# A change to a kernel

A Trainium2 kernel in raw Bass. Each change is traced through the code before it is run; then its result is given, and at the end why.

## The inputs

From the reference program:

~~~python
D_MODEL = 1024
BATCH = 1
SEQ = 512
DEPTH = 2
HEAD_DIM = 64
N_HEADS = D_MODEL // HEAD_DIM
SB_HEADS = N_HEADS // 2
NSA_HEADS = N_HEADS - SB_HEADS
NSA_KV_GROUPS = 2
FOX_HEADS = N_HEADS
CMP_LEN = 32
CMP_STRIDE = 16
SEL_LEN = 64
SEL_TOP = 16
WINDOW = 512
N_BRANCH = 3
Q_BLOCK = 128
ROPE_THETA = 500000.0
ROT_DIM = HEAD_DIM // 4
D_FF = 256 * ((8 * D_MODEL // 3 + 255) // 256)
CONV_WIDTH = 3
NORM_EPS = 1e-6
N_EVEN = (DEPTH + 1) // 2
N_ODD = DEPTH // 2
SB_W = SB_HEADS * HEAD_DIM
NSA_QW = NSA_HEADS * HEAD_DIM
NSA_KVW = NSA_KV_GROUPS * HEAD_DIM
EVEN_SPLITS = (SB_W, SB_W, SB_W, NSA_QW) + (NSA_KVW,) * 6 + (NSA_HEADS * N_BRANCH,)
EVEN_IN = sum(EVEN_SPLITS)
FOX_W = FOX_HEADS * HEAD_DIM
ODD_SPLITS = (FOX_W, FOX_W, FOX_W, FOX_HEADS)
ODD_IN = sum(ODD_SPLITS)
DEPTH_2 = 1
CTX_LEN = 256
GRID_W = 64
NA_HEADS = 8
NA_WIDTH = NA_HEADS * HEAD_DIM
NA_WIN_ROWS = 8
NA_WIN_COLS = 16
GM_GROUPS = 8
GM_CHUNK = 128
GM_WIDTH = D_MODEL // 2
PEER_HEADS = 8
EPS = 1e-6
def setup_inputs(seed=0):
    out = dict(first_inputs(seed))
    for name, value in second_inputs(seed + 1).items():
        if name != "x":
            out[name + "_2"] = value
    return out
def setup_inputs(seed=0):
    import zlib
    import numpy as np
    out = dict(_drawn_inputs(seed))
    spreads = {}
    factors = {'attn_norm': 2.957,
     'ev_cmp_pos_k': 8.0,
     'ffn_conv_b': 3.838,
     'final_norm': 2.691,
     'ctx_2': 6.579,
     'c_ctx_2': 4.355,
     'ada_b_2': 3.747,
     'norm1_g_2': 8.0,
     'norm2_g_2': 192.842,
     'na_rpb_2': 200.0,
     'gm_ln_g_2': 64.0,
     'gm_bs_2': 34.594,
     'w_proj_a_2': 2.861,
     'final_g_2': 178.181}
    for name, (base, spread) in spreads.items():
        noise = np.random.default_rng([zlib.crc32(name.encode()), seed]).standard_normal(out[name].shape)
        drawn = base * np.exp(spread * noise) if base else spread * noise
        out[name] = jnp.asarray(drawn.astype(out[name].dtype))
    for name, factor in factors.items():
        out[name] = (out[name] * factor).astype(out[name].dtype)
    return out
~~~

## The kernel

This version passes the check below. Parts that the changes do not touch are left out, as marked.

~~~python
import itertools
from contextlib import ExitStack
import numpy as np
import concourse.bass as bass
from concourse import mybir
F32 = mybir.dt.float32
F32R = mybir.dt.float32r
U32 = mybir.dt.uint32
ALU = mybir.AluOpType
ACT = mybir.ActivationFunctionType
AX = mybir.AxisListType
P = 128
D = 1024
KT = D // P
# ... lines 15 to 28 left out
HK = 128
# ... lines 30 to 36 left out
G_TOK = 32
TD = T - P
G_BATCH = TD // G_TOK
PEER_GROUPS = 16
AHEAD = 6
FILLS = {n: a for a, n in enumerate((0, 2, 3, 5, 6, 8))}
SCALE = 0.125
# ... lines 44 to 67 left out
    def next(self, *event):
        self.n += self.step
        if event:
            self.marks[event] = self.n
        return self.sem, self.step
    def mark(self, *event):
        self.marks[event] = self.n
    def here(self):
        return self.sem, self.n
    def at(self, *event):
        return self.sem, self.known[event] if self.known else 1
class Bank:
    def __init__(self, table, signals):
        self.known, self.signals, self.marks = table.get("taken", {}), signals, {}
    def taken(self, u, signal):
        self.marks[u] = (signal.name, signal.n)
    def at(self, u):
        name, n = self.known.get(u, ("act_done", 1))
        return self.signals[name].sem, n
def program(nc, io, table):
    top = ExitStack()
    te, ve, sc, gp, sy = nc.tensor, nc.vector, nc.scalar, nc.gpsimd, nc.sync
# ... lines 90 to 95 left out
    w_hi_made, w_lo_made, w_used = signal("weights_hi"), signal("weights_lo"), signal("weights_used")
    bank_of = Bank(table, signals)
    def sb(stack, name, shape, dt=F32):
        return stack.enter_context(nc.sbuf_tensor(name, shape, dt))
    bank = [top.enter_context(nc.psum_tensor(f"bank{b}", [P, 512], F32)) for b in range(8)]
    lin = bank[0:2]
# ... lines 102 to 140 left out
    def fetch_weights(U):
        for u in U:
            src, s = units[u], raw_slot[u]
            if raw_before[u] is not None:
                sy.wait_ge(*w_lo_made.at(raw_before[u]))
            sy.dma_start(w_raw[s][:, 0:width(u)], io[src][fetched[src]]).then_inc(*w_in[s].next(u))
            fetched[src] += 1
    def take(n, fetch=True):
        a = taken_units[0]
        taken_units[0] += n
        U = list(range(a, a + n))
        if fetch:
            fetch_weights(U)
        return U
    def width(u):
        return FFH * P if units[u] == "w11" else D
    def split_hi(u):
        if u < n_units:
            s, n = u % 2, width(u)
            sc.wait_ge(*w_in[raw_slot[u]].at(u))
            if u >= 2:
                sc.wait_ge(*w_used.at(u - 2))
            sc.activation(w_hi[s][:, 0:n], w_raw[raw_slot[u]][:, 0:n], ACT.Copy).then_inc(*w_hi_made.next(u))
    def split_lo(u):
        if u < n_units:
            s, n = u % 2, width(u)
            ve.wait_ge(*w_hi_made.at(u))
            ve.tensor_tensor(w_lo[s][:, 0:n], w_raw[raw_slot[u]][:, 0:n], w_hi[s][:, 0:n], ALU.subtract).then_inc(*w_lo_made.next(u))
# ... lines 169 to 173 left out
    def unit(u, groups, ready=None):
        s = u % 2
        te.wait_ge(*w_hi_made.at(u))
        if u >= 2:
            te.wait_ge(*bank_of.at(u - 2))
        step = 0
        for low in (False, True):
            if low:
                te.wait_ge(*w_lo_made.at(u))
            for out, blocks in groups:
                for k, (w, hi, lo) in enumerate(blocks):
# ... lines 185 to 187 left out
                    for wt, moving in (((wl, hi),) if low else ((wh, hi), (wh, lo))):
                        m = te.matmul(out, wt, moving, start=(not low and k == 0 and moving is hi), stop=(low and k == len(blocks) - 1))
                        step += 1
                        if low and out is groups[-1][0] and k == len(blocks) - 1:
                            m.then_inc(*w_used.next(u))
                        if step % 3 == 0:
                            yield
    def run(steps, n=1 << 30):
        for _ in range(n):
            if next(steps, "ended") == "ended":
                break
# ... lines 199 to 209 left out
    def loaded(name):
        return signal(name, 16)
# ... lines 212 to 261 left out
    def rstd_scalar(name):
# ... lines 263 to 265 left out
        sc.activation(ny[:, :], t_bank[1][:, :], ACT.Copy).then_inc(*act.next(name, "rstd"))
# ... lines 267 to 350 left out
    def twin_norm(name, ctx_name, before, squares, cx, hc_hi, hc_lo):
# ... lines 352 to 379 left out
        def scalar():
# ... lines 381 to 385 left out
            sc.activation(ny[:, :], s_bank[1][:, :], ACT.Copy).then_inc(*act.next("final", "rstd"))
# ... lines 387 to 425 left out
    def out_scalar(name, U, then=None, gain=None):
# ... lines 427 to 433 left out
    def out_vector(name, U, then=None, gain=None, by=None, beside=None):
        for n, u in enumerate(U):
# ... lines 436 to 438 left out
            ve.wait_ge(*w_used.at(u))
            if by is None:
                ve.tensor_tensor(x[:, n, :], lin[u % 2][:, :], x[:, n, :], ALU.add).then_inc(*dve.next(name, "x", n))
            else:
                ve.scalar_tensor_tensor(x[:, n, :], lin[u % 2][:, :], by(n), x[:, n, :], ALU.mult, ALU.add).then_inc(*dve.next(name, "x", n))
# ... lines 444 to 446 left out
    def out_proj(name, before, hi, lo, then, gain=None, by=None):
        U = take(KT)
# ... lines 449 to 487 left out
    def nsa(norm_name, st, o_hi, o_lo):
        names = ("gates", "k_cmp", "v_cmp", "k_sel", "k_win", "v_sel", "v_win")
        U, UQ = dict(zip(names, take(7))), take(4)
# ... lines 491 to 590 left out
        def first_vector():
            def take_made(name):
                u = U[name]
                ve.wait_ge(*w_used.at(u))
                n = 24 if name == "gates" else P
                scaled(made[name][:, :], lin[u % 2][0:n, :], n).then_inc(*dve.next("made", name))
# ... lines 597 to 639 left out
            ve.wait_ge(*w_used.at(UQ[0]))
# ... lines 641 to 644 left out
        slots = 4 * TT * 3
# ... lines 646 to 700 left out
        def scalar():
            after(sc, "nsa projections")
            for g in range(slots + 3):
                m, b, p, i, w = place(g)
                if 2 <= g < slots + 2:
                    m2, b2, p2, i2, w2 = place(g - 2)
                    for hh in range(2):
# ... lines 708 to 711 left out
                        sc.activation(PT[hh][b2][0:n, 0:(w2 + P - 1) // P, :], t_bank[hh][0:n, 0:max(w2, P)].rearrange("p (j q) -> p j q", q=P),
                                      ACT.Copy).then_inc(*act.next("nsa moved", hh, g - 2))
# ... lines 714 to 721 left out
                if g >= 3 and (g - 3) % 12 == 11:
                    p2 = (g - 3) // 12
                    sc.wait_ge(*pe.at("nsa sums", 1, g - 3))
                    sc.activation(o_hi[:, 4 + p2, :], o_banks[p2 % 2][:, :], ACT.Copy).then_inc(*act.next("nsa out", p2))
        def vector():
            ve.wait_ge(*pool.at("masks"))
            for g in range(slots + 3):
# ... lines 729 to 751 left out
                if g < slots:
                    if p < 3 and g % 12 == 2:
                        split_lo(UQ[p + 1] + 1)
                    if p < 3 and g % 12 == 9:
                        ve.wait_ge(*w_used.at(UQ[p + 1]))
# ... lines 757 to 781 left out
    def pair_scalar(U, buffers, s, name, p):
# ... lines 783 to 789 left out
        turned(v[s][:, :, :], lin[U[2] % 2], TT).then_inc(*act.next(name, "ready", p))
        bank_of.taken(U[2], act)
    def pair_tensor(U, buffers, name, p):
# ... lines 793 to 796 left out
        turn(vT, lin[U[2] % 2], TT).then_inc(*pe.next(name, "v turned", p))
        yield
    def pair_vector(U, buffers, s, name, p, gain=None, flip=False):
        q, k, v, vT = buffers
        for n, dst in enumerate((q[s], k[s], vT)):
# ... lines 802 to 804 left out
            ve.wait_ge(*w_used.at(U[n]))
            to = dst[:, ::-1] if flip and n else dst[:, :]
            if n == 0 and gain is not None:
                ve.scalar_tensor_tensor(dst[:, :], lin[U[n] % 2][:, :], gain, ny[:, :], ALU.mult, ALU.mult).then_inc(*dve.next(name, "q", p))
            else:
                scaled(to, lin[U[n] % 2][:, :]).then_inc(*dve.next(name, "qkv"[n], p))
# ... lines 811 to 813 left out
    def stick(before, st, o_hi, o_lo):
        U = [take(3) for _ in range(4)]
# ... lines 816 to 828 left out
        def tensor():
            after(te, before)
            run(pair_tensor(U[0], buffers, "sb", 0))
            for m in range(steps + 2):
# ... lines 833 to 835 left out
                if i == 0:
                    more = pair_tensor(U[p + 1], buffers, "sb", p + 1) if p < 3 else iter(())
# ... lines 838 to 867 left out
        def scalar():
# ... lines 869 to 872 left out
            for m in range(steps + 2):
# ... lines 874 to 876 left out
                if i == 0:
                    more = pair_scalar(U[p + 1], buffers, (p + 1) % 2, "sb", p + 1) if p < 3 else iter(())
# ... lines 879 to 889 left out
                if m >= 2:
                    for hh in range(2):
                        sc.wait_ge(*pe.at("sb turned", hh, m - 2))
                        sc.activation(PT[hh][m % 2][:, 0:i2 + 1, :], t_bank[hh][:, 0:(i2 + 1) * P].rearrange("p (j q) -> p j q", q=P),
                                      ACT.Copy).then_inc(*act.next("sb moved", hh, m - 2))
# ... lines 895 to 906 left out
                if m >= 2 and i2 == TT - 1:
                    sc.wait_ge(*pe.at("sb sums", 1, m - 2))
                    sc.activation(o_hi[:, p2, :], o_banks[p2 % 2][:, :], ACT.Copy).then_inc(*act.next("sb out", p2))
        def vector():
# ... lines 911 to 915 left out
            for m in range(steps + 2):
# ... lines 917 to 919 left out
                if i == 0:
                    more = pair_vector(U[p + 1], buffers, (p + 1) % 2, "sb", p + 1, flip=True) if p < 3 else iter(())
# ... lines 922 to 952 left out
    def modulation(layer, before, st):
        RING = 4
# ... lines 955 to 995 left out
    def ffn(layer, norm_name, before, st, then, gain=None):
# ... lines 997 to 1015 left out
        def scalar():
            for half, (U, V) in enumerate(halves):
                for f in range(FFH):
# ... lines 1019 to 1033 left out
                    sc.activation(g_hi[:, f, :], gf[:, :], ACT.Copy).then_inc(*act.next(name, "g hi", half, f))
# ... lines 1035 to 1047 left out
        def vector():
            products = products_vector()
            for half, (U, V) in enumerate(halves):
                for f in range(FFH):
# ... lines 1052 to 1062 left out
                    ve.wait_ge(*w_used.at(ua))
                    ve.wait_ge(*dve.here())
                    scaled(a_in[:, 2:T + 2], lin[ua % 2][:, :]).then_inc(*dve.next(name, "a", half, f))
# ... lines 1066 to 1076 left out
                    ve.wait_ge(*w_used.at(ub))
                    scaled(bn[:, :], lin[ub % 2][:, :]).then_inc(*dve.next(name, "b", half, f))
# ... lines 1079 to 1109 left out
    def fox(norm_name, before, st, o_hi, o_lo):
        uf = take(1)[0]
        U = [take(3) for _ in range(8)]
# ... lines 1113 to 1131 left out
        def tensor():
# ... lines 1133 to 1136 left out
            turn(vT, lin[U[0][2] % 2], TT).then_inc(*pe.next("fx", "v turned", 0))
            for m in range(steps + 1):
                p, i = divmod(m, TT)
                kw = (i + 1) * P
                if i == 0:
                    more = pair_tensor(U[p + 1], buffers, "fx", p + 1) if p < 7 else iter(())
# ... lines 1143 to 1174 left out
        def scalar():
# ... lines 1176 to 1190 left out
            turned(v[0][:, :, :], lin[U[0][2] % 2], TT).then_inc(*act.next("fx", "ready", 0))
            bank_of.taken(U[0][2], act)
            for m in range(steps + 1):
                p, i = divmod(m, TT)
                kw = (i + 1) * P
                if i == 0:
                    more = pair_scalar(U[p + 1], buffers, (p + 1) % 2, "fx", p + 1) if p < 7 else iter(())
                if m:
                    p2, i2 = divmod(m - 1, TT)
                    for hh in range(2):
                        sc.wait_ge(*pe.at("fx turned", hh, m - 1))
                        sc.activation(PT[hh][(m - 1) % 2][:, 0:i2 + 1, :], t_bank[hh][:, 0:(i2 + 1) * P].rearrange("p (j q) -> p j q", q=P),
                                      ACT.Copy).then_inc(*act.next("fx moved", hh, m - 1))
# ... lines 1204 to 1211 left out
                if m and i == 0:
                    sc.wait_ge(*pe.at("fx sums", 1, m - 1))
                    sc.activation(o_hi[:, p2, :], o_banks[p2 % 2][:, :], ACT.Copy).then_inc(*act.next("fx out", p2))
        def vector():
# ... lines 1216 to 1220 left out
            ve.wait_ge(*w_used.at(uf))
            scaled(z[:, :], lin[uf % 2][:, :]).then_inc(*dve.next("fx f"))
            bank_of.taken(uf, dve)
            ve.wait_ge(*w_used.at(U[0][0]))
            ve.scalar_tensor_tensor(q[0][:, :], lin[U[0][0] % 2][:, :], -SCALE, ny[:, :], ALU.mult, ALU.mult).then_inc(*dve.next("fx", "q", 0))
# ... lines 1226 to 1237 left out
            ve.wait_ge(*w_used.at(U[0][1]))
            scaled(k[0][:, :], lin[U[0][1] % 2][:, :]).then_inc(*dve.next("fx", "k", 0))
            bank_of.taken(U[0][1], dve)
            split_lo(U[0][2] + 1)
            ve.wait_ge(*w_used.at(U[0][2]))
            scaled(vT[:, :], lin[U[0][2] % 2][:, :]).then_inc(*dve.next("fx", "v", 0))
# ... lines 1244 to 1246 left out
            for m in range(steps + 1):
                p, i = divmod(m, TT)
                kw = (i + 1) * P
                if i == 0:
                    more = pair_vector(U[p + 1], buffers, (p + 1) % 2, "fx", p + 1, -SCALE) if p < 7 else iter(())
# ... lines 1252 to 1286 left out
    def neighbour(norm_name, before, st, y_hi, y_lo, hc_hi, hc_lo):
        U = [take(3) for _ in range(4)]
# ... lines 1289 to 1308 left out
        def pair_tensor_ctx(p):
# ... lines 1310 to 1322 left out
            turn(vT, lin[U[p][2] % 2], TT).then_inc(*pe.next("na v turned", p))
# ... lines 1324 to 1326 left out
        def pair_scalar_ctx(p):
# ... lines 1328 to 1331 left out
            for n, dst in enumerate((q[s][:, :], k[s][:, local], vT[:, local])):
# ... lines 1333 to 1337 left out
                sc.wait_ge(*w_used.at(u))
                sc.activation(dst.rearrange("p (c r) -> p c r", c=DH), by_column(lin[u % 2][:, :]), ACT.Copy,
                              scale=1.0 if n else -SCALE).then_inc(*act.next("na", "qkv"[n], p))
                if n:
                    sc.activation((k[s] if n == 1 else vT)[:, NA_CTX:], x_bank[:, (n - 1) * CTX:n * CTX], ACT.Copy).then_inc(*act.next("na ctx", n, p))
# ... lines 1343 to 1346 left out
            turned(v[s][:, 0:TT, :], lin[U[p][2] % 2], TT).then_inc(*act.next())
# ... lines 1348 to 1356 left out
        def tensor():
            run(pair_tensor_ctx(0))
            for m in range(steps + 1):
                p, i = divmod(m, TT)
                if i == 0:
                    more = pair_tensor_ctx(p + 1) if p < 3 else iter(())
# ... lines 1363 to 1391 left out
        def scalar():
# ... lines 1393 to 1396 left out
            for m in range(steps + 1):
                p, i = divmod(m, TT)
                if i == 0:
                    more = pair_scalar_ctx(p + 1) if p < 3 else iter(())
# ... lines 1401 to 1415 left out
                if m and i == 0:
                    p2 = p - 1
                    sc.wait_ge(*pe.at("na sums", 1, m - 1))
                    sc.activation(y_hi[:, p2, :].rearrange("p (r c) -> p r c", c=DH), by_row(o_bank[:, :]), ACT.Copy).then_inc(*act.next("na out", p2))
        def vector():
            after(ve, before)
            run(pair_vector_ctx(0))
            for m in range(steps + 1):
                p, i = divmod(m, TT)
                if i == 0:
                    more = pair_vector_ctx(p + 1) if p < 3 else iter(())
# ... lines 1427 to 1469 left out
    def gating(before, st, y_hi, y_lo):
        V, U = take(CT), take(CT)
# ... lines 1472 to 1512 left out
        def scalar():
# ... lines 1514 to 1517 left out
            for k, u in enumerate(V):
                split_hi(u + 1)
                sc.wait_ge(*w_used.at(u))
                sc.activation(gv[:, k, :], lin[u % 2][:, :], ACT.Gelu_apprx_tanh).then_inc(*act.next("gv", k))
                bank_of.taken(u, act)
            def gelu_u(k):
                u = U[k]
                split_hi(u + 1)
                sc.wait_ge(*w_used.at(u))
                sc.activation(gu[:, k, :], lin[u % 2][:, :], ACT.Gelu_apprx_tanh).then_inc(*act.next("gu", k))
# ... lines 1528 to 1536 left out
            sc.wait_ge(*w_used.at(U[2]))
            sc.activation(gu[:, 2, :], lin[U[2] % 2][:, :], ACT.Gelu_apprx_tanh).then_inc(*act.next("gu", 2))
# ... lines 1539 to 1542 left out
            for n in range(TT):
                sc.wait_ge(*pe.at("gv turned", n))
                sc.activation(vn[:, n, :], t_bank[n % 2][:, :], ACT.Copy).then_inc(*act.next("vn", n))
            for k in range(CT):
                sc.wait_ge(*dve.at("gm mixed", k))
                sc.activation(y_hi[:, k, :], mix[k % 2][:, :], ACT.Copy).then_inc(*act.next("gm hi", k))
        def vector():
# ... lines 1550 to 1558 left out
            split_lo(U[1] + 1)
            split_lo(U[2] + 1)
# ... lines 1561 to 1566 left out
            split_lo(U[3] + 1)
# ... lines 1568 to 1582 left out
    def merge(before, st, a_hi, a_lo, b_hi, b_lo, m_hi, m_lo):
        U = [take(3) for _ in range(KT)]
# ... lines 1585 to 1587 left out
        def tensor():
            after(te, before)
            for n, (ua, ub, uc) in enumerate(U):
# ... lines 1591 to 1594 left out
                run(unit(uc, [(lin[uc % 2][:, :], [(k, a_hi[:, k, :], a_lo[:, k, :]) for k in range(CT)]),
                              (x_bank[:, :], [(CT + k, b_hi[:, k, :], b_lo[:, k, :]) for k in range(CT)])]))
        def scalar():
            after(sc, before)
            sc.preload_act_table_set("sigmoid_and_others")
            for n, (ua, ub, uc) in enumerate(U):
                for name, u, dst in (("ga", ua, ga), ("gb", ub, gb)):
                    split_hi(u + 1)
                    sc.wait_ge(*w_used.at(u))
                    if n:
                        sc.wait_ge(*dve.at("merged", n - 1))
                    sc.activation(dst[:, :], lin[u % 2][:, :], ACT.Sigmoid).then_inc(*act.next(name, n))
                    bank_of.taken(u, act)
                split_hi(uc + 1)
                sc.wait_ge(*dve.at("merged", n))
                sc.activation(m_hi[:, n, :], mm[:, :], ACT.Copy).then_inc(*act.next("m hi", n))
        def vector():
            after(ve, before)
            for n, (ua, ub, uc) in enumerate(U):
                for u in (ua, ub, uc):
                    split_lo(u + 1)
                ve.wait_ge(*w_used.at(uc))
                ve.wait_ge(*act.at("gb", n))
                ve.tensor_tensor(ga[:, :], lin[uc % 2][:, :], ga[:, :], ALU.mult).then_inc(*dve.next("merge a", n))
                bank_of.taken(uc, dve)
# ... lines 1620 to 1628 left out
    u_dram = nc.dram_tensor("hidden_ahead", (AHEAD * H8, P, TD), F32).ap()
    g_dram = nc.dram_tensor("expert_weights", (G_BATCH, P, HK, G_TOK), F32).ap()
    u_out = [signal(f"u_out{b}", 16) for b in range(2)]
    g_out = [signal(f"g_out{b}", 16) for b in range(2)]
    dense = slice(P, T)
    hd_blocks = [(k, h_hi[:, k, dense], h_lo[:, k, dense]) for k in range(KT)]
    def hd_unit(u):
        return unit(u, [(lin[u % 2][:, 0:TD], hd_blocks)])
    def ahead_scalar(U, stage, first):
        for n, u in enumerate(U, first):
            b = n % 2
            split_hi(u + 1)
            yield
            sc.wait_ge(*w_used.at(u))
            if n >= 2:
                sc.wait_ge(*u_out[b].at(n - 2))
            sc.activation(stage[b][:, :], lin[u % 2][:, 0:TD], ACT.Copy).then_inc(*act.next("ahead", n))
            bank_of.taken(u, act)
            sc.wait_ge(*act.here())
            sc.dma_start(u_dram[n], stage[b][:, :]).then_inc(*u_out[b].next(n))
# ... lines 1649 to 1662 left out
    def keys(before, st, vals, index, work):
        U = take(16)
# ... lines 1665 to 1667 left out
        keys_in = loaded("keys_in")
# ... lines 1669 to 1681 left out
        def scalar():
            after(sc, before)
            sc.dma_start(keysT[:, :, :], io["keys"]).then_inc(*keys_in.next("in"))
            for j in range(17):
                if j < 16:
                    u = U[j]
                    split_hi(u + 1)
                    sc.wait_ge(*w_used.at(u))
                    if j >= 2:
                        sc.wait_ge(*pe.at("key scores", j - 2))
                    sc.activation(qT[j % 2][:, :], lin[u % 2][:, :], ACT.Copy).then_inc(*act.next("query", j))
                    bank_of.taken(u, act)
                if j:
# ... lines 1695 to 1698 left out
                    sc.activation(ps[b][:, :, :], t_bank[b][:, :].rearrange("p (n k) -> p n k", n=TT), ACT.Copy).then_inc(*act.next("key scores", j - 1))
# ... lines 1700 to 1719 left out
    def combine(before, st, vals, index, work, stage, gT, iT, jT, less_g, less_i, own_h, own_g, own_e, first_rows):
        U = take(32)
# ... lines 1722 to 1736 left out
        slot16_in = loaded("slot16_in")
        def turn_res(i):
            te.wait_ge(*dve.at("slots", i))
            if i >= 2:
                te.wait_ge(*act.at("slots", i - 1))
            for n in range(3):
                m = te.transpose(t_bank[0][:, n * P:(n + 1) * P], res[i % 2][:, n, :], ident[:, :])
            m.then_inc(*pe.next("slots", i))
        def tensor():
            after(te, before)
            for n, u in enumerate(U):
                run(hd_unit(u))
# ... lines 1749 to 1757 left out
        def take_res(i):
            sc.wait_ge(*pe.at("slots", i))
            for n, dst, scale in ((0, gT, 1.0), (1, iT, 1.0), (2, jT, 1.0), (0, less_g, -1.0), (1, less_i, -1.0)):
                sc.activation(dst[:, (i - 1) * P:i * P], t_bank[0][:, n * P:(n + 1) * P], ACT.Copy, scale=scale).then_inc(*act.next("slots", i))
        def scalar():
# ... lines 1763 to 1765 left out
            more = ahead_scalar(U, stage, 0)
# ... lines 1767 to 1769 left out
            run(more, 14)
            sc.wait_ge(*pe.at("whole h"))
            for half in range(2):
                sc.activation(own_h[:, half * KT // 2:(half + 1) * KT // 2, :], o_banks[half][:, :].rearrange("p (k c) -> p k c", c=P), ACT.Copy).then_inc(*act.next("own h"))
            exp(0)
            run(more, 16)
            exp(1)
            run(more, 16)
            exp(2)
            run(more)
# ... lines 1780 to 1783 left out
        def vector():
# ... lines 1785 to 1787 left out
            def finish(i):
# ... lines 1789 to 1797 left out
                ve.tensor_reduce(r[:, 2, :], o3[1], AX.X, ALU.add).then_inc(*dve.next("slots", i))
                ve.wait_ge(*dve.here())
                if i == 0:
                    ve.scalar_tensor_tensor(own_f[:, :], r[:, 1, :], float(P), r[:, 2, :], ALU.mult, ALU.add).then_inc(*dve.next())
                    ve.wait_ge(*dve.here())
                    ve.tensor_copy(own_e[:, :], own_f[:, :]).then_inc(*dve.next("own e"))
                    ve.tensor_copy(own_g[:, :], r[:, 0, :]).then_inc(*dve.next("own g"))
                    ve.wait_ge(*dve.here())
            o3 = [o[:, :, :, :].rearrange("p h k a -> p (h k) a") for o in oh]
            for i in range(TT):
# ... lines 1808 to 1825 left out
                for n, (at, by) in enumerate(((32, -8.0), (48, -4.0), (64, -3.0))):
# ... lines 1827 to 1841 left out
                if i == 3:
                    ve.wait_ge(*pe.at("slots", 1))
# ... lines 1844 to 1862 left out
                        o = oh[1][:, heads, :, :]
                        gp.wait_ge(*dve.at("places", 1, i))
                        gp.tensor_tensor(o, o, idxf[:, heads, 1, :].unsqueeze(2).to_broadcast([P, 4, K16, K16]), ALU.mult).then_inc(*pool.next("picked", i))
        tensor()
        scalar()
        vector()
# ... lines 1869 to 1875 stand in the diff
        B = [sb(st, f"oneB{b}", [P, 4, P]) for b in range(HOLD)]
        G = [sb(st, f"G{b}", [P, HK, G_TOK]) for b in range(2)]
        away = [sb(st, f"away{b}", [P, P]) for b in range(2)]
        iota_in = loaded("iota_in")
        banks = s_bank + t_bank
        groups = TD // 4
# ... lines 1882 to 1889 stand in the diff
                if s >= 4:
                    te.wait_ge(*act.at("G", s - 4))
# ... lines 1892 to 1898 stand in the diff
            more = ahead_scalar(U, stage, 32)
            sc.wait_ge(*iota_in.at("in"))
            def last_one(s):
                if s < groups:
                    t = 4 * s + 3
                    if s >= HOLD:
# ... lines 1905 to 1907 left out
                    sc.activation(away[s % 2][:, :], iota[:, :], ACT.Abs, bias=less_i[:, t:t + 1]).then_inc(*act.next())
                    sc.wait_ge(*act.here())
                    sc.activation(A[s % HOLD][:, 3, :], away[s % 2][:, :], ACT.Relu, scale=less_g[:, t:t + 1],
                                  bias=gT[:, t:t + 1]).then_inc(*act.next("last one A", s))
            for s in range(3):
                last_one(s)
# ... lines 1914 to 1920 stand in the diff
                last_one(s + 3)
                sc.wait_ge(*pe.at("G", s))
                sc.activation(G[half][:, :, grp * 4:grp * 4 + 4], banks[s % 4][:, :].rearrange("p (t i) -> p i t", t=4),
                              ACT.Copy).then_inc(*act.next("G", s))
                if grp == G_TOK // 4 - 1:
                    sc.wait_ge(*act.here())
                    sc.dma_start(g_dram[batch], G[half][:, :, :]).then_inc(*g_out[half].next(batch))
            run(more)
        def vector():
            after(ve, before)
            ve.wait_ge(*iota_in.at("in"))
            for s in range(groups):
                if s >= HOLD:
                    ve.wait_ge(*pe.at("G", s - HOLD))
                for n in range(3):
                    t = 4 * s + n
                    ve.tensor_scalar(A[s % HOLD][:, n, :], iota[:, :], iT[:, t:t + 1], gT[:, t:t + 1], ALU.is_equal, ALU.mult).then_inc(*dve.next("one A", s))
                if s % 2 == 0:
                    ve.tensor_tensor(B[s % HOLD][:, :, :], iota[:, :].unsqueeze(1).to_broadcast([P, 4, P]),
# ... lines 1940 to 1947 stand in the diff
            gp.wait_ge(*iota_in.at("in"))
            for s in range(1, groups, 2):
                if s >= HOLD:
                    gp.wait_ge(*pe.at("G", s - HOLD))
                for n in range(4):
                    t = 4 * s + n
                    gp.tensor_scalar(B[s % HOLD][:, n, :], iota[:, :], jT[:, t:t + 1], None, ALU.is_equal).then_inc(*pool.next("one B", s))
        tensor()
        scalar()
# ... lines 1957 to 1962 stand in the diff
        n = 0
        for c in range(SLOTS // CHUNK + 1):
            for kind, chunk in (("u", c), ("v", c - 1)):
                if 0 <= chunk < SLOTS // CHUNK:
                    for slot in range(chunk * CHUNK, (chunk + 1) * CHUNK):
                        yield n, kind, slot
                        n += 1
    def fetch_row(ring, own_e, n, kind, slot):
        if n >= RING:
            gp.wait_ge(*dve.at("own row", n - RING))
        gp.indirect_dma_start(ring[n % RING][:, :], None, io["u_rows" if kind == "u" else "v_rows"],
                              bass.IndirectOffsetOnAxis(ap=own_e[:, slot:slot + 1], axis=0)).then_inc(*rows_in[n % RING].next(n))
    def first_rows(ring, own_e):
# ... lines 1976 to 1982 stand in the diff
            if n in FILLS:
                ahead.append(take(KT, False))
        Gin = sb(st, "Gin", [P, G_BATCH, H8, G_TOK])
        af = [hf[j][:, 0:TD] for j in range(2)]
        e_parts = [[sb(st, f"e_{n}{b}", [P, KT, TD], F32R) for n in ("hi", "lo")] for b in range(2)]
        quarters = [sb(st, f"ahead{s}", [P, 2, TD]) for s in range(2)]
        own_a = sb(st, "own_a", [P, SLOTS])
        own_w = sb(st, "own_w", [P, SLOTS])
        own_y = sums[:, :].rearrange("p (k c) -> p k c", c=P)
        g_in = [loaded(f"G_in{half}") for half in range(2)]
        quarter_in = [loaded(f"ahead_in{s}") for s in range(2)]
        fetches = 2 * SLOTS
        room, start = [], 5
        for n in range(len(whole)):
# ... lines 1997 to 2001 left out
        def fetch_g(g, half, last):
            if last is not None:
                sy.wait_ge(*dve.at("weighted", last, KT // 2 * half + KT // 2 - 1))
            i = slice(KT // 2 * half, KT // 2 * (half + 1))
            sy.dma_start(Gin[:, :, i, :].rearrange("p b i t -> p b (i t)"),
                         g_dram[:, :, g * H8 + i.start:g * H8 + i.stop, :].rearrange("b p i t -> p b (i t)")).then_inc(*g_in[half].next(g))
        def fetch_ahead(a, q):
            if a < AHEAD:
                if q >= 2:
                    sy.wait_ge(*act.at("gelu", a, 2 * q - 3))
                elif a:
                    sy.wait_ge(*act.at("gelu", a - 1, 2 * q + 5))
                at = a * KT + 2 * q
                sy.dma_start(quarters[q % 2][:, :, :], u_dram[at:at + 2, :, :].rearrange("u p t -> p u t")).then_inc(*quarter_in[q % 2].next(a, q))
        def out_units(V, g, hi, lo):
            blocks = [(k, hi[:, k, :], lo[:, k, :]) for k in range(KT)]
            for n, u in enumerate(V):
                run(unit(u, [(lin[u % 2][:, 0:TD], blocks)], (lambda k: dve.at("e", g, k)) if n == 0 else None))
                if g == PEER_GROUPS - 1 and n == 0:
                    te.wait_ge(*dve.at("own row", fetches - 1))
                    for k in range(KT):
                        m = te.transpose(s_bank[k // 4][:, k % 4 * P:(k % 4 + 1) * P], own_y[:, k, :], ident[:, :])
# ... lines 2024 to 2029 stand in the diff
                out_units(V, g, *e_parts[0])
                if n in FILLS:
                    out_units(ahead[FILLS[n]], FILLS[n], *e_parts[1])
        order = []
        def gelu(g, j, src):
# ... lines 2035 to 2038 left out
        def hidden_hi(g, j, hi):
            sc.wait_ge(*dve.at("weighted", g, j))
            sc.activation(hi[:, j, :], af[j % 2], ACT.Copy).then_inc(*act.next("e hi", g, j))
        def hidden_lo(g, j, hi, lo, own, n):
# ... lines 2043 to 2047 left out
            run(own, n)
            ve.wait_ge(*act.at("e hi", g, j))
            ve.tensor_tensor(lo[:, j, :], f, hi[:, j, :], ALU.subtract).then_inc(*dve.next("e", g, j))
        def fill_scalar(a, j):
            if j == 0 and a:
                sc.wait_ge(*w_used.at(ahead[a - 1][KT - 1]))
            if j % 2 == 0:
                sc.wait_ge(*quarter_in[j // 2 % 2].at(a, j // 2))
            gelu(a, j, quarters[j // 2 % 2][:, j % 2, :])
            hidden_hi(a, j, e_parts[1][0])
        def own_scalar():
            for n, kind, slot in own_rows():
                if kind == "u" and slot % CHUNK == CHUNK - 1:
                    now = slice(slot + 1 - CHUNK, slot + 1)
                    sc.wait_ge(*dve.at("own row", n))
                    sc.activation(own_w[:, now], own_a[:, now], ACT.Gelu_apprx_tanh).then_inc(*act.next("own gelu", slot))
                yield
        def own_vector():
            for n, kind, slot in own_rows():
                row = ring[n % RING][:, :].rearrange("p (k c) -> p k c", c=P)
                if kind == "v" and slot % CHUNK == 0:
                    now = slice(slot, slot + CHUNK)
                    ve.wait_ge(*act.at("own gelu", slot + CHUNK - 1))
                    ve.tensor_tensor(own_w[:, now], own_w[:, now], own_g[:, now], ALU.mult).then_inc(*dve.next())
                    ve.wait_ge(*dve.here())
                ve.wait_ge(*rows_in[n % RING].at(n))
                if kind == "u":
                    ve.scalar_tensor_tensor(row, row, 1.0, own_h[:, :, :], ALU.mult, ALU.mult,
                                            accum_out=own_a[:, slot:slot + 1]).then_inc(*dve.next("own row", n))
                elif slot == 0:
                    ve.tensor_scalar(own_y, row, own_w[:, 0:1], None, ALU.mult).then_inc(*dve.next("own row", n))
                else:
                    ve.wait_ge(*dve.at("own sum", slot - 1))
                    ve.scalar_tensor_tensor(own_y, row, own_w[:, slot:slot + 1], own_y, ALU.mult, ALU.add).then_inc(*dve.next("own row", n))
                if kind == "v":
                    dve.mark("own sum", slot)
                yield
# ... lines 2085 to 2090 stand in the diff
            def own_rows_done():
                run(own, used_by(done - 1) - used_by(done - 2))
            for i, (g, U, V) in enumerate(whole):
                for j, u in enumerate(U):
                    split_hi(u + 1)
                    sc.wait_ge(*w_used.at(u))
                    gelu(g, j, lin[u % 2][:, 0:TD])
                    bank_of.taken(u, act)
# ... lines 2099 to 2101 left out
                for n, u in enumerate(V):
                    split_hi(u + 1)
# ... lines 2104 to 2112 left out
                if i in FILLS:
                    for u in ahead[FILLS[i]]:
                        split_hi(u + 1)
                        own_rows_done()
                        done += 1
        def add_out(n, u, g):
            ve.wait_ge(*w_used.at(u))
            ve.scalar_tensor_tensor(x[:, n, dense], lin[u % 2][:, 0:TD], mod[:, 5 * KT + n, 0:1], x[:, n, dense], ALU.mult, ALU.add).then_inc(*dve.next("peer", "x", g, n))
            bank_of.taken(u, dve)
        def add_own():
            ve.wait_ge(*pe.at("own y"))
            for n in range(KT):
                ve.scalar_tensor_tensor(x[:, n, 0:P], s_bank[n // 4][:, n % 4 * P:(n % 4 + 1) * P], mod[:, 5 * KT + n, 0:1], x[:, n, 0:P],
# ... lines 2126 to 2131 stand in the diff
                for j, u in enumerate(U):
                    split_lo(u + 1)
                    if i == 0 and j == 0:
                        run(own, start)
                    hidden_lo(g, j, *e_parts[0], own, used_by(done) - used_by(done - 1))
                    done += 1
                for n, u in enumerate(V):
                    split_lo(u + 1)
                    if i in FILLS:
                        hidden_lo(FILLS[i], n, *e_parts[1], own, used_by(done) - used_by(done - 1))
                    else:
                        run(own, used_by(done) - used_by(done - 1))
# ... lines 2144 to 2148 left out
                if i in FILLS:
                    for n, u in enumerate(ahead[FILLS[i]]):
                        split_lo(u + 1)
                        run(own, used_by(done) - used_by(done - 1))
                        done += 1
                        add_out(n, u, FILLS[i])
        def sync():
# ... lines 2156 to 2166 stand in the diff
                if i:
                    fetch_weights(U)
                fetch_weights(V[:2])
                if i in FILLS:
                    a = FILLS[i]
                    fetch_g(a, 0, g)
# ... lines 2173 to 2177 left out
                    fetch_weights(ahead[a][:1])
                    fetch_g(g + 1, 0, a)
                    fetch_weights(ahead[a][1:2])
                    fetch_ahead(a + 1, 0)
                    fetch_weights(ahead[a][2:4])
                    fetch_ahead(a + 1, 1)
                    fetch_g(g + 1, 1, a)
                    fetch_weights(ahead[a][4:])
# ... lines 2186 to 2192 left out
        def gpsimd():
            rows = itertools.islice(own_rows(), RING, None)
            for n, kind, slot in rows:
                fetch_row(ring, own_e, n, kind, slot)
            after(gp, before)
            gp.wait_ge(*pe.at("own y"))
# ... lines 2199 to 2219 left out
    with ExitStack() as st:
        o_hi = sb(st, "o_hi", [P, KT, T], F32R)
        o_lo = sb(st, "o_lo", [P, KT, T], F32R)
        with ExitStack() as s2:
            nsa("attn0", s2, o_hi, o_lo)
        with ExitStack() as s2:
            stick("nsa", s2, o_hi, o_lo)
# ... lines 2227 to 2229 left out
    with ExitStack() as st:
        o_hi = sb(st, "fo_hi", [P, KT, T], F32R)
        o_lo = sb(st, "fo_lo", [P, KT, T], F32R)
        with ExitStack() as s2:
            fox("attn1", "ffn0", s2, o_hi, o_lo)
        out_proj("od_out", "fox", o_hi, o_lo, "ffn_norm1", ffn_gain[1])
    with ExitStack() as st:
        cx = sb(st, "ctx_x", [P, KT, CTX])
        cx_in = loaded("ctx_in")
# ... lines 2239 to 2242 left out
        with ExitStack() as s2:
            ffn(1, "ffn_norm1", "od_out", s2, "final")
        ya = [sb(st, f"ya{p}", [P, CT, T], F32R) for p in range(2)]
        with ExitStack() as s2:
            hc_hi = sb(s2, "hc_hi", [P, KT, CTX], F32R)
            hc_lo = sb(s2, "hc_lo", [P, KT, CTX], F32R)
            twin_norm("norm1", "ctx", "ffn1", "final", cx, hc_hi, hc_lo)
            neighbour("norm1", "ctx", s2, *ya, hc_hi, hc_lo)
        yb = [sb(st, f"yb{p}", [P, CT, T], F32R) for p in range(2)]
        with ExitStack() as s2:
            gating("neighbour", s2, *yb)
        with ExitStack() as s2:
            m_hi = sb(s2, "m_hi", [P, KT, T], F32R)
            m_lo = sb(s2, "m_lo", [P, KT, T], F32R)
            merge("gating", s2, *ya, *yb, m_hi, m_lo)
            out_proj("out2", "merge", m_hi, m_lo, "norm2", by=lambda n: mod[:, 2 * KT + n, 0:1])
    norm("norm2", "out2", "norm2", lambda k: scaled_g[:, 2, k:k + 1], lambda k: mod[:, 3 * KT + k, 0:1])
    with ExitStack() as st:
        ring = [sb(st, f"own_row{r}", [P, D]) for r in range(RING)]
        own = sb(st, "own_h", [P, KT, P]), sb(st, "own_g", [P, HK]), sb(st, "own_e", [P, HK], U32)
        s1 = ExitStack()
        stage = [sb(s1, f"u_stage{b}", [P, TD]) for b in range(2)]
        slots = [sb(s1, n, [P, TD]) for n in ("gT", "iT", "jT", "less_g", "less_i")]
        with ExitStack() as s2:
            tops = sb(s2, "pvals", [P, TT, 16, K16]), sb(s2, "pindex", [P, TT, 16, K16], U32)
            work = [sb(s2, f"pwork{j}", [P, 256]) for j in range(2)]
            with ExitStack() as s3:
# ... lines 2270 to 2278 stand in the diff
    found = {name: s.marks for name, s in signals.items()}
    found["taken"] = bank_of.marks
    top.close()
    return found
def units_of(w, blocks=KT):
# ... lines 2284 to 2331 left out
def layout(a):
# ... lines 2333 to 2365 left out
    U = a["peer_u_2"][0].reshape(PEER_GROUPS, 8, P, KT, P).transpose(0, 1, 4, 3, 2).reshape(PEER_GROUPS, 8, P, D)
    V = a["peer_v_2"][0].reshape(PEER_GROUPS, 8, P, KT, P).transpose(0, 3, 2, 1, 4).reshape(PEER_GROUPS, 8, P, D)
    u8.append(U[:AHEAD].reshape(-1, P, D))
    for n, g in enumerate(range(AHEAD, PEER_GROUPS)):
# ... lines 2370 to 2391 left out
    for n, key in enumerate(("ev_cmp_w_k", "ev_cmp_w_v")):
# ... lines 2393 to 2422 left out
~~~

## The check

Each version is built for the chip and then run in the instruction-level simulator with its race detector on. The run must end, and the outputs must be finite and agree with the reference within bounds. A version can fail by a data race, a semaphore race, a deadlock, NaN or inf, wrong values, a read of memory that it has not written, or a refusal by the build. The simulator fills memory that was never written with NaN and refuses most reads of bytes that still belong to an earlier tile. The race detector takes semaphore waits and drains, with what follows from them, as order. Queue order serves between TensorE's matmuls and transposes, except in the row-tile case below; on another engine it does not order a compute instruction's write after an earlier compute instruction's read, whatever the distance. It also counts as data races, when nothing orders them, two engines on one PSUM bank and 32-partition quadrant, reads included; two matmuls from different row tiles of one tiling mode into one bank and quadrant; and two Pool instructions in which different Q7 cores both read or both write the same 16 partitions, the cores being counted from each operand's start partition. A wait on an engine's compute instruction covers its earlier compute instructions. Most reads of SBUF or PSUM bytes last written under another tensor's name are refused, padding included.

## Change 1, to the kernel above

~~~diff
--- before.py
+++ after.py
@@ -1869,7 +1869,7 @@
         gpsimd()
         ended("combine")
     def scatter(before, st, stage, gT, iT, jT, less_g, less_i):
-        U = take(16)
+        U, late = take(14), take(2)
         iota = sb(st, "iota", [P, P])
         HOLD = 5
         A = [sb(st, f"oneA{b}", [P, 4, P]) for b in range(HOLD)]
@@ -1882,8 +1882,8 @@
         def tensor():
             after(te, before)
             for s in range(groups):
-                if s % 6 == 0:
-                    more = hd_unit(U[s // 6])
+                if s % 7 == 0:
+                    more = hd_unit(U[s // 7])
                 te.wait_ge(*dve.at("one A", s))
                 te.wait_ge(*act.at("last one A", s))
                 te.wait_ge(*(pool if s % 2 else dve).at("one B", s))
@@ -1892,7 +1892,8 @@
                 for n in range(4):
                     m = te.matmul(banks[s % 4][:, n * P:(n + 1) * P], B[s % HOLD][:, n, :], A[s % HOLD][:, n, :], start=True, stop=True)
                 m.then_inc(*pe.next("G", s))
-                run(more, (2, 1, 1, 2, 1, 2)[s % 6])
+                run(more, 2 if s % 7 == 0 else 1)
+            run(more)
         def scalar():
             after(sc, before)
             sc.dma_start(iota[:, :], tabs("iota", P)).then_inc(*iota_in.next("in"))
@@ -1914,7 +1915,7 @@
             for s in range(groups):
                 batch, grp = divmod(s, G_TOK // 4)
                 half = batch % 2
-                if s % 6 == 2 or s >= 6 and s % 6 == 1:
+                if s % 7 == 2 or s >= 7 and s % 7 == 1:
                     run(more, 1)
                 if grp == 0 and batch >= 2:
                     sc.wait_ge(*g_out[half].at(batch - 2))
@@ -1940,8 +1941,8 @@
                                      jT[:, 4 * s:4 * s + 4].unsqueeze(2).to_broadcast([P, 4, P]), ALU.is_equal).then_inc(*dve.next("one B", s))
                 if s == 7:
                     ve.wait_ge(*w_lo_made.at(U[0]))
-                if s % 6 == 1 and s >= 6:
-                    split_lo(U[s // 6 - 1] + 1)
+                if s % 7 == 1 and s >= 7:
+                    split_lo(U[s // 7 - 1] + 1)
             split_lo(U[-1] + 1)
         def gpsimd():
             after(gp, before)
@@ -1957,6 +1958,7 @@
         vector()
         gpsimd()
         ended("scatter")
+        return late
     SLOTS, CHUNK, RING = HK, 8, 8
     rows_in = [signal(f"rows_in{r}", 16) for r in range(RING)]
     def own_rows():
@@ -1976,7 +1978,7 @@
         gp.wait_ge(*dve.at("own e"))
         for n, kind, slot in itertools.islice(own_rows(), RING):
             fetch_row(ring, own_e, n, kind, slot)
-    def experts(before, st, ring, own_h, own_g, own_e):
+    def experts(before, st, ring, own_h, own_g, own_e, late):
         whole, ahead = [], []
         for n, g in enumerate(range(AHEAD, PEER_GROUPS)):
             whole.append((g, take(KT, False), take(KT, False)))
@@ -2024,6 +2026,8 @@
                     m.then_inc(*pe.next("own y"))
         def tensor():
             after(te, before)
+            for u in late:
+                run(hd_unit(u))
             for n, (g, U, V) in enumerate(whole):
                 for u in U:
                     run(hd_unit(u))
@@ -2085,6 +2089,14 @@
         def scalar():
             after(sc, before)
             sc.preload_act_table_set("gelu_apprx_tanh_and_others")
+            for b, u in enumerate(late):
+                split_hi(u + 1)
+                sc.wait_ge(*w_used.at(u))
+                sc.wait_ge(*g_out[b].at(G_BATCH - 2 + b))
+                sc.activation(quarters[b][:, 0, :], lin[u % 2][:, 0:TD], ACT.Copy).then_inc(*act.next("ahead", KT * AHEAD - 2 + b))
+                bank_of.taken(u, act)
+                sc.wait_ge(*act.here())
+                sc.dma_start(u_dram[KT * AHEAD - 2 + b], quarters[b][:, 0, :]).then_inc(*u_out[b].next(KT * AHEAD - 2 + b))
             own = own_scalar()
             run(own, start)
             done = 0
@@ -2126,6 +2138,8 @@
                                         ALU.mult, ALU.add).then_inc(*dve.next())
         def vector():
             after(ve, before)
+            for u in late:
+                split_lo(u + 1)
             own = own_vector()
             done = 0
             for i, (g, U, V) in enumerate(whole):
@@ -2156,11 +2170,12 @@
             fetch_weights(whole[0][1][:5])
             after(sy, before)
             for b in range(2):
-                sy.wait_ge(*u_out[b].at(KT * AHEAD - 2 + b))
                 sy.wait_ge(*g_out[b].at(G_BATCH - 2 + b))
             fetch_g(AHEAD, 0, None)
             fetch_g(AHEAD, 1, None)
             fetch_weights(whole[0][1][5:])
+            for b in range(2):
+                sy.wait_ge(*u_out[b].at(KT * AHEAD - 2 + b))
             fetch_ahead(0, 0)
             fetch_ahead(0, 1)
             for i, (g, U, V) in enumerate(whole):
@@ -2270,9 +2285,9 @@
                 keys("norm2", s3, *tops, work)
             combine("keys", s2, *tops, work, stage, *slots, *own, lambda: first_rows(ring, own[2]))
         with ExitStack() as s2:
-            scatter("combine", s2, stage, *slots)
+            late = scatter("combine", s2, stage, *slots)
         s1.close()
-        experts("scatter", st, ring, *own)
+        experts("scatter", st, ring, *own, late)
     y_out = signal("y_out", 16)
     norm_out("final_g", "peer", "peer", lambda k: col("final_g", k), y_out)
     assert taken_units[0] == n_units
~~~

### Trace

1. The hunks in order.
   - `scatter` takes 14 units as `U` and 2 as `late`, instead of 16.
   - The tensor loop starts a unit every 7 groups, with 2,1,1,1,1,1,1 steps, and ends with `run(more)`.
   - The scalar loop resumes `ahead_scalar` at s%7 of 2 and 1.
   - The vector loop runs `split_lo` at s%7==1.
   - `scatter` returns `late`, and `experts` accepts it.
   - `experts` tensor runs `hd_unit` on both late units, writing lin[u%2].
   - `experts` scalar splits the next unit, copies lin into `quarters[b][:, 0, :]`, and sends it to `u_dram[46+b]` with `u_out[b]`.
   - `experts` vector adds two `split_lo` calls.
   - `experts` sync moves its `u_out` waits below `fetch_g(AHEAD, 0/1)` and the U[5:] fetch.
   - The callers pass `late` along.

2. Sizes. T = 512 and P = 128, so TD = 384, G_BATCH = 12 and groups = 96. Ahead units number KT·AHEAD = 48: 32 in `combine`, numbers 32..45 in `scatter`, and 46, 47 late. `take(14)` followed by `take(2)` issues the same fetches in the same order as `take(16)`.

3. Does every unit finish issuing in the tensor loop? `hd_unit` has 8 blocks: 16 high and 8 low matmuls, 24 in all, with a yield every 3, so 8 yields. One period gives 2+6 = 8 resumptions; the eighth issues matmul 24, which carries `w_used`. The index s//7 runs from 0 to 13 (s = 91). That last unit gets 2+1+1+1+1 = 6 resumptions by s = 95, and `run(more)` issues the rest. Nothing is dropped.

4. Can the scalar, vector and tensor loops block each other? `combine` resumes 14, 16 and 16 times over 32 units, which fits two yields per unit; the second would be in left-out line 1649 or after. With that, s=2 splits U[1], s=8 drains U[0], s=9 splits U[2], and so on to s=92, which drains U[12], and s=93, which splits late[0]; the final run drains U[13]. U[0] is fully issued at tensor s=6, ahead of scalar s=8. Vector does `split_lo(U[1])` at s=8. Tensor first needs that low half at its sixth resumption, s=11. At the end U[13] is split high at s=86, split low at vector s=92, and its low half is asked for at s=95. No cycle appears.

5. Is the chain of splits continuous into `experts`? `scatter` ends with `split_lo(U[-1] + 1)`, which is late[0]. In `experts` the late loops split late[1] and then whole[0]'s first unit, on both engines; the main loop then continues with `u + 1`. Each `split_hi` waits `w_used.at(u - 2)`. For late[1] that is U[13], already issued. For the first whole unit it is late[0], run by the new tensor loop. Banks also follow, because `bank_of.taken(u, act)` is recorded for the late units. This closes.

6. Legality of the late copy. ScalarE reads PSUM and writes fp32 SBUF, then issues the DMA after `sc.wait_ge(*act.here())`. `quarters[b][:, 0, :]` is [128, 384], matching `lin[u % 2][:, 0:TD]`. The later load into `quarters` by `fetch_ahead(0, q)` follows the moved `u_out[b].at(46 + b)` wait, so that overwrite and the DRAM read are ordered.

7. What did the removed position of the `u_out` waits protect? `s1.close()` releases `stage` and the slots before `experts` allocates. Counting from the base of `s1`, in bytes per partition:
   - stage[0] 0–1536 and stage[1] 1536–3072; five slots to 10752; iota to 11264;
   - A (5 × 2048) to 21504; B to 31744;
   - G[0] to 48128; G[1] to 64512; away to 65536.

   Then `experts` allocates, in printed order:
   - Gin, 12·8·32·4 = 12288, at 0–12288;
   - four e_parts of 12288, to 61440;
   - quarters[0] 61440–64512; quarters[1] 64512–67584.

   This takes the allocator to reuse released space in stack order. Gin then covers both stage buffers.

8. Who still reads `stage` when Gin is written? Units n = 44 (b=0) and n = 45 (b=1) are sent from `stage` by `sc.dma_start(u_dram[n], stage[b][:, :]).then_inc(*u_out[b].next(n))`. n = 44 is issued at s=92. n = 45 is issued in the final `run(more)`, after batch 11's G DMA. `ahead_scalar` waits only for n-2, so the last such waits cover 42 and 43. Previously sync waited for 46 and 47, which covered every stage DMA, before `fetch_g`. Now sync does `after(sy, before)`, the two `g_out` waits, then `fetch_g(AHEAD, 0, None)`, which writes Gin[:, :, 0:4, :]: bytes 0–512, 1024–1536, 2048–2560 and so on, inside both stage buffers.

9. Does another line order them? `g_out[1].at(11)` reports a different DMA, issued before n = 45. The Trainium skill's DMA page states that nothing orders DMAs across the engines and that completion is not FIFO per issuing engine; only the completion semaphore orders them. The new late code waits on `g_out[b]`, not `u_out[b].at(44 + b)`. The bodies of `after` and `ended` are left out; an engine's issued count does not include a DMA's completion, and the explicit `u_out`/`g_out` waits behind `after(sy, before)` in the passing code are consistent with that. The stage read and the Gin write are therefore unordered.

10. The new write to `quarters[0]` meets a second such question. By step 7 it lies at 61440–64512, the tail of G[1]. Its guard for b=0 is `g_out[0].at(10)`, the DMA of G[0]. The DMA of G[1] is batch 11 on `g_out[1]`, which scalar waits for only at b=1, after the write. `sc.wait_ge(*w_used.at(u))` covers TensorE work and says nothing about that DMA. Under that layout this is another unordered read and write.

11. Could `u_out` itself be a semaphore fault? Two DMAs may be in flight on one `u_out[b]` (44 and 46), since no wait separates them. The only later wait is for the full total, reached only when both have landed, so it is not ambiguous.

12. Weighing. The scheduling, the splits and the values hold. Two overwrites of released buffers lack a wait: Gin over `stage`, with its `u_out` wait moved below, and `quarters[0]` over G[1], guarded by the other half's semaphore. The order is missing on every schedule, so the race detector should report a data race before any value check. The remaining doubt is the unseen `after`/`ended` and the exact placement.

Verdict before the run: it fails with a data race (chance of passing: 8 in 100).

### Result

The version read memory that it had not written, or went out of bounds.

~~~text
RuntimeError: Attempt to read data for sbuf tensor G1 (id: 262) accessed memory that's potentially conflicting with
  - ahead0 (line 99, 
~~~

## Trying a fix

Step 10 found this: the refused read of `G1` is batch 11's DMA, still reading when the late copy writes `ahead0`, the name of `quarters[0]`; the message is cut after `line 99`. The repair must supply both `g_out` waits, and step 8's missing `stage` waits before `fetch_g`.

~~~diff
--- before.py
+++ after.py
@@ -2093,5 +2093,7 @@
                 split_hi(u + 1)
                 sc.wait_ge(*w_used.at(u))
-                sc.wait_ge(*g_out[b].at(G_BATCH - 2 + b))
+                for half in range(2):
+                    sc.wait_ge(*g_out[half].at(G_BATCH - 2 + half))
+                sc.wait_ge(*u_out[b].at(KT * AHEAD - 4 + b))
                 sc.activation(quarters[b][:, 0, :], lin[u % 2][:, 0:TD], ACT.Copy).then_inc(*act.next("ahead", KT * AHEAD - 2 + b))
                 bank_of.taken(u, act)
@@ -2171,4 +2173,5 @@
             after(sy, before)
             for b in range(2):
+                sy.wait_ge(*u_out[b].at(KT * AHEAD - 4 + b))
                 sy.wait_ge(*g_out[b].at(G_BATCH - 2 + b))
             fetch_g(AHEAD, 0, None)
~~~

Both G DMAs now end before either late copy, and the DMAs of units 44 and 45 end before `Gin` is written over `stage`. The new sync wait counts 44 and 45 while 46 and 47 may follow on the same semaphores; ScalarE's own wait orders those increments after the counted ones. No new wait depends on a later instruction, and space is unchanged. The left-out lines and the changed pacing in `scatter` remain the risk. Chance of passing: 86 in 100.

The patched version passed the check.

The run confirms that the refused read is gone; the patched version was not run on a chip. The "both `g_out` waits" of the try asks too much: the one for batch 10 was already there, and `quarters[0]` needs `g_out[1]` at batch 11. The patch orders both overlaps. The `stage` waits were never tested alone.

## Why change 1 failed

The deciding rule is in the check's text: most reads of SBUF or PSUM bytes last written under another tensor's name are refused. Before the change, only sync's `fetch_ahead` first filled `quarters`, and it stood behind both `g_out` waits.

A chip could be harmed too (not run): the Trainium skill's DMA page gives only the completion semaphore as order, so part of batch 11's weights could be sent out overwritten.

The trace in hindsight. Step 10 found the reported pair, with correct bytes. Step 12 went wrong: "the race detector should report a data race before any value check". It weighed a race only against wrong values and never asked whether a late DMA read of overwritten bytes is refused outright. The check's text says it is. The verdict therefore named the wrong kind of failure.

The fault in steps 8 and 9 is closed in the patched version by `sy.wait_ge(*u_out[b].at(KT * AHEAD - 4 + b))`; no run reported it, and it rests on the left-out bodies of `after` and `ended` adding no wait for those DMAs. Step 11 holds for the failing version's wait for the total. Sync's new wait for 44 and 45 leaves 46 and 47 uncounted on the same semaphores. That is safe because ScalarE waits for 44 or 45 before it issues 46 or 47, so the uncounted increments come after the counted ones.

To carry over. When a change writes a buffer laid over released space, match the overlapped bytes to the semaphore of the DMA that still reads them, index by index. If that DMA can still be reading when the write lands, expect a refused read as well as a race.
